# A change to a kernel

A Trainium2 kernel in raw Bass. Each change is traced through the code before it is run; then its result is given, and at the end why.

## The inputs

From the reference program:

~~~python
D_MODEL = 1024
BATCH = 1
SEQ = 1024
DEPTH = 2
DEC_BATCH = 1
DEC_SEQ = 256
PAST_LEN = 128
N_MIXERS = 2
N_CONV_LAYERS = (DEPTH + 1) // 2
N_ATTN_LAYERS = DEPTH // 2
CONV_WIDTH = 31
N_HEADS = 16
HEAD_DIM = D_MODEL // N_HEADS
N_KV_HEADS = 4
GROUP = N_HEADS // N_KV_HEADS
WINDOW = 128
BLOCK = 128
D_FF = 2752
FFN_CONV_WIDTH = 3
LN_EPS = 1e-5
NEG_BIG = -1e30
DEEPNORM_ALPHA = (2.0 * DEPTH) ** 0.25
DEEPNORM_BETA = (8.0 * DEPTH) ** -0.25
kernel_name = "hybrid_conformer_swa_convffn_encoder"
_drawn_inputs = setup_inputs
def setup_inputs(seed: int = 0) -> dict:
    key = jax.random.key(seed)
    ks = jax.random.split(key, 32)
    D, F, KVD = D_MODEL, D_FF, N_KV_HEADS * HEAD_DIM
    nA, nB = N_CONV_LAYERS, N_ATTN_LAYERS
    def nrm(k, shape, scale):
        return jax.random.normal(k, shape, jnp.float32) * scale
    def gain(k, shape):
        return 1.0 + nrm(k, shape, 0.02)
    beta = DEEPNORM_BETA
    w_k = nrm(ks[10], (nB, D, KVD), D ** -0.5)
    w_v = nrm(ks[11], (nB, D, KVD), D ** -0.5 * beta)
    return {
        "x_prompt": nrm(ks[0], (BATCH, SEQ, D), 1.0),
        "x_sample": nrm(ks[1], (DEC_BATCH, DEC_SEQ, D), 1.0),
        "conv_w_pw1": nrm(ks[2], (nA, D, 2 * D), D ** -0.5),
        "conv_b_pw1": nrm(ks[3], (nA, 2 * D), 0.02),
        "conv_w_dw": nrm(ks[4], (nA, CONV_WIDTH, D), CONV_WIDTH ** -0.5),
        "conv_b_dw": nrm(ks[5], (nA, D), 0.02),
        "conv_norm_g": gain(ks[6], (nA, D)),
        "conv_norm_b": nrm(ks[7], (nA, D), 0.02),
        "conv_w_pw2": nrm(ks[8], (nA, D, D), D ** -0.5 * beta),
        "conv_b_pw2": nrm(ks[9], (nA, D), 0.02),
        "attn_w_q": nrm(ks[12], (nB, D, N_HEADS * HEAD_DIM), D ** -0.5),
        "attn_w_kv": jnp.concatenate([w_k, w_v], axis=-1),
        "attn_w_o": nrm(ks[13], (nB, N_HEADS * HEAD_DIM, D), D ** -0.5 * beta),
        "attn_sink": nrm(ks[14], (nB, N_HEADS), 0.5),
        "ffn_w_up": nrm(ks[15], (DEPTH, D, 2 * F), D ** -0.5),
        "ffn_w_dw": nrm(ks[16], (DEPTH, FFN_CONV_WIDTH, 2 * F), FFN_CONV_WIDTH ** -0.5),
        "ffn_b_dw": nrm(ks[17], (DEPTH, 2 * F), 0.02),
        "ffn_w_down": nrm(ks[18], (DEPTH, F, D), F ** -0.5 * beta),
        "ln_mix_g": gain(ks[19], (DEPTH, D)),
        "ln_mix_b": nrm(ks[20], (DEPTH, D), 0.02),
        "ln_ffn_g": gain(ks[21], (DEPTH, D)),
        "ln_ffn_b": nrm(ks[22], (DEPTH, D), 0.02),
    }
def setup_inputs(seed=0):
    import zlib
    import numpy as np
    out = dict(_drawn_inputs(seed))
    spreads = {}
    factors = {'conv_b_pw1': 8.0,
     'conv_b_dw': 6.591,
     'conv_norm_g': 22.647,
     'conv_norm_b': 24.206,
     'conv_b_pw2': 21.607,
     'attn_sink': 8.0,
     'ffn_b_dw': 6.666}
    for name, (base, spread) in spreads.items():
        noise = np.random.default_rng([zlib.crc32(name.encode()), seed]).standard_normal(out[name].shape)
        drawn = base * np.exp(spread * noise) if base else spread * noise
        out[name] = __import__('jax').numpy.asarray(drawn.astype(out[name].dtype))
    for name, factor in factors.items():
        out[name] = (out[name] * factor).astype(out[name].dtype)
    return out
~~~

## The kernel

This version passes the check below. Parts that the changes do not touch are left out, as marked.

~~~python
from contextlib import ExitStack
import concourse.bass as bass
from concourse import mybir
F32 = mybir.dt.float32
F32R = mybir.dt.float32r
I32 = mybir.dt.int32
ALU = mybir.AluOpType
ACT = mybir.ActivationFunctionType
AX_X = mybir.AxisListType.X
P = 128
HALF = 512
RAW = 4
RING = 8
# ... lines 14 to 18 left out
    def one(self):
        self.n += 1
        return 1
    def now(self):
        return self.loop + self.n
    def rounds(self, engine, count, body, per_round):
        body(0, True)
        before = self.n
        with engine.Fori(1, count) as i:
            self.loop = i * per_round - per_round
            body(i, False)
        assert self.n == before + per_round, (self.n - before, per_round)
        self.n, self.loop = before + (count - 1) * per_round, 0
def trunk(nc, w, out_prompt, out_sample, residual_dram):
    D = w["x_prompt"].shape[2]
    S0, S1 = w["x_prompt"].shape[1], w["x_sample"].shape[1]
    T = S0 + S1
    TT = T // P
    KT = D // P
    T0 = S0 // P
    TAPS = w["conv_w_dw"].shape[1]
    PAD = TAPS // 2
    NKV = 4
    NH = w["attn_sink"].shape[1]
    GROUP = NH // NKV
    HD = D // NH
    KVD = NKV * HD
    F = w["ffn_w_down"].shape[1]
    FT = F // P
# ... lines 48 to 54 stand in the diff
    FAR = 1.0e35
    CHUNKS = [(0, HALF), (HALF, HALF), (S0, S1)]
    assert S0 == 2 * HALF and S1 <= HALF and FR == 64 and D == 2 * HALF and HD == 64
    GROUPS = (FT - 1) // 2
    assert 2 * GROUPS + 1 == FT and GROUPS % 2 == 0
    CONV_COLS = 2 * FT + 1
# ... lines 61 to 63 left out
    B_FFN0 = B_PW2 + 2 * KT
# ... lines 65 to 67 left out
    B_O = B_Q + KT * UNIT
    B_FFN1 = B_O + 2 * KT
    N_PIECES = B_FFN1 + N_FFN
    FFN_BASE = [B_FFN0, B_FFN1]
    with ExitStack() as ctx:
        def sb(name, shape, dt=F32, where=ctx):
            return where.enter_context(nc.sbuf_tensor(name, shape, dt))
        def sem(name):
            return ctx.enter_context(nc.semaphore(name))
        XH = sb("x_hi", [P, KT, T], F32R)
        XL = sb("x_lo", [P, KT, T], F32R)
        y = sb("y", [P, TT, D])
        raw = sb("raw_pieces", [P, RAW, HALF])
        WH = sb("w_hi", [P, RING, HALF], F32R)
        WL = sb("w_lo", [P, RING, HALF], F32R)
        ident = sb("ident", [P, P])
        ffn_tab = sb("ffn_conv_table", [P, DEPTH, 4, CONV_COLS])
        conv_tab = sb("conv_table", [P, KT, TAPS])
        chan = sb("channel_table", [P, 5 + 2 * NORMS, KT])
        stats = sb("stats", [P, 2, 2, 6])
        mv = sb("mean_var", [P, TT, 2])
        std = sb("std", [P, TT])
        rstd = sb("rstd", [P, TT])
# ... lines 91 to 93 left out
        with ExitStack() as a:
            WIDE = PAD + S0 + PAD + S1 + PAD
            glu = sb("glu", [P, 2, WIDE], where=a)
            glu_hi = sb("glu_hi", [P, WIDE], F32R, where=a)
            glu_lo = sb("glu_lo", [P, WIDE], F32R, where=a)
            acc = sb("conv_acc", [P, 2, S0 + PAD + S1], where=a)
# ... lines 100 to 105 stand in the diff
            ffn_rows = sb("ffn_rows", [CONV_COLS, DEPTH, 4, P], where=a)
            conv_rows = sb("conv_rows", [TAPS, D], where=a)
            chan_rows = sb("chan_rows", [(5 + 2 * NORMS) * KT, P], where=a)
            dist_i = sb("distance_int", [P, 3 * P], I32, where=a)
        with ExitStack() as a:
            gain = sb("gain_rows", [P, D], where=a)
            shift = sb("shift_rows", [P, D], where=a)
            HH = sb("h_hi", [P, 2, T], F32R, where=a)
            HL = sb("h_lo", [P, 2, T], F32R, where=a)
# ... lines 115 to 137 left out
        conv = y[:].rearrange("p t d -> p (t d)").rearrange("p (k t) -> p k t", k=KT)
        act_out = y[:, TT - 2:TT, :].rearrange("p b (k t) -> p b k t", t=P)
        q_sb = conv
        bank = [ctx.enter_context(nc.psum_tensor(f"bank{i}", [P, HALF], F32)) for i in range(8)]
# ... lines 142 to 148 left out
        pool_step = sem("pool_step")
        pool_passed = sem("pool_passed")
        tab_turned = sem("tables_turned")
        tab_kept = sem("tables_kept")
        vec_step = sem("vec_step")
        act_passed = sem("act_passed")
        turned = sem("tile_turned")
        turned_hi = sem("turned_hi")
        turned_lo = sem("turned_lo")
# ... lines 158 to 162 left out
        diag_ready = sem("diagonals_ready")
        taps_done = sem("taps_done")
        acc_ready = sem("acc_ready")
        conv_done = sem("conv_done")
# ... lines 167 to 177 left out
        gains_landed = sem("gains_landed")
        bias_landed = sem("bias_landed")
        ln_ready = sem("ln_ready")
        gained = sem("gained")
# ... lines 182 to 187 stand in the diff
        proj_done = sem("proj_done")
        proj_kept = sem("proj_kept")
        ffn_up = sem("ffn_up_done")
# ... lines 191 to 196 left out
        down_kept = sem("ffn_down_kept")
# ... lines 198 to 214 left out
        out_rows = [out_prompt[0, t * P:(t + 1) * P, :] for t in range(T0)] + \
                   [out_sample[0, t * P:(t + 1) * P, :] for t in range(TT - T0)]
        residual_rows = [residual_dram[t * P:(t + 1) * P, :] for t in range(TT)]
        def cols(t):
            return slice(t * P, (t + 1) * P)
# ... lines 220 to 225 left out
        def _(sp):
# ... lines 227 to 292 left out
            for n in range(2):
                for k in range(KT):
                    p = B_O + n * KT + k
                    slot_free(p)
                    for s in range(2):
                        sp.dma_start(raw[s * HD:(s + 1) * HD, p % RAW, :],
# ... lines 299 to 304 stand in the diff
            return range(max(lo, n - 1), min(hi, n + 2))
        KEYS_TO = [sum(len(key_blocks(n)) for n, _, _ in ATT[:i]) for i in range(len(ATT) + 1)]
# ... lines 307 to 318 stand in the diff
        H_CHUNK = [0 if (t + 1) * P < HALF else 1 if t < T0 else 2 for t in range(TT)]
        CONV_CHUNKS = [(0, HALF - 1, 0), (HALF - 1, HALF + 1, HALF - 1), (S0, S1, S0 + 1)]
        RAW_COL = [1, 1 + HALF, 1 + S0 + 1]
        def norm_vectors(ln):
# ... lines 323 to 341 left out
        END_ORDER_V = steps("add 0, add 1, add 2, add 3, stats 0, stats 1, norm 0, stats 2, norm 1, stats 3, "
                            "norm 2, add 4, add 5, norm 3, low 0, stats 4, low 1, stats 5, norm 4, low 2, "
                            "norm 5, low 3, add 6, add 7, stats 6, stats 7, norm 6, low 4, norm 7, low 5, "
                            "add 8, add 9, stats 8, stats 9, norm 8, low 6, norm 9, low 7, low 8, low 9")
        END_ORDER_S = steps("dev 0, dev 1, dev 2, dev 3, high 0, high 1, dev 4, high 2, dev 5, high 3, dev 6, "
                            "dev 7, k 0.0, high 4, high 5, dev 8, dev 9, k 1.0, high 6, high 7, v 0, v 1, "
                            "high 8, v 2, v 3, high 9, k 0.1, k 1.1, v 4, v 5, v 6, v 7, k 0.2, k 1.2, v 8, v 9")
# ... lines 349 to 357 stand in the diff
            pool.memset(ident[:], 0.0).then_inc(pool_step, step.one())
            pool.wait_ge(pool_step, step.now())
            pool.affine_select(out=ident[:], in_=ident[:], compare_op=ALU.not_equal, fill=1.0, base=0,
                               pattern=[[-1, P]], channel_multiplier=1).then_inc(consts_ready, 1)
            pool.memset(eps[:], EPS).then_inc(consts_ready, 1)
            def split(p, landed_value, used_value):
# ... lines 364 to 367 left out
                pool.tensor_copy(WH[:, p % RING, :], raw[:, p % RAW, :]).then_inc(piece_hi, 1)
# ... lines 369 to 384 left out
            def stretch(first, end):
                rounds = (end - first) // RING
                per = 16 * (RING // RAW) * transfers[first]
                if rounds > 1:
                    with pool.Fori(0, rounds) as i:
                        for p in range(first, first + RING):
                            split(p, i * per + landed(p), i * RING + p - RING + 1)
                            split_low(p, i * RING + p + 1)
                    first += rounds * RING
                for p in range(first, end):
                    split(p, landed(p), p - RING + 1)
                    split_low(p, p + 1)
            def normalise_half(i):
                nk, b = len(key_blocks(ATT[i][0])) * P, i % 3
                pool.wait_ge(recip_ready, i + 1)
                for r in range(GROUP // 2, GROUP):
# ... lines 401 to 408 stand in the diff
            for i in range(len(ATT)):
                if i < RING - 1:
# ... lines 411 to 419 stand in the diff
            def product(out, left, right, first, last, uses=0):
                mm = pe.matmul(out, left[0], right[0], start=first, stop=False)
                if owed[0]:
                    mm.then_inc(piece_used, 1)
                pe.matmul(out, left[0], right[1], start=False, stop=False)
                owed[0] = bool(uses)
                return pe.matmul(out, left[1], right[0], start=False, stop=last)
            def rounds(count, body):
                body(0, True)
                with pe.Fori(1, count) as i:
                    body(i, False)
# ... lines 431 to 467 left out
            def back_tile(t):
# ... lines 469 to 471 left out
                for k in range(KT):
                    mm = pe.transpose(bank[4 + 2 * (t % 2) + k // 4][:, cols(k % 4)], normed[:, t, cols(k)],
                                      ident[:])
                mm.then_inc(cn_turned, 1)
            def pair_chunk(p, left, right, c0, n, last_chunk, between={}):
                for b, q in ((left, p), (right, p + UNIT)):
                    for k in range(KT):
                        between.get(KT * (q > p) + k, lambda: None)()
# ... lines 480 to 496 stand in the diff
                for c in range(2):
                    for ch, (c0, n) in enumerate(CHUNKS):
                        s = 3 * c + ch
                        if first and c == 0:
                            pe.wait_ge(turned_lo, 2 * TILES_TO[ch])
# ... lines 502 to 505 left out
                        pair_chunk(B_PW1 + 4 * c, 2 * ch, 2 * ch + 1, c0, n, ch == 2).then_inc(pw1_done, 1)
                    if c == 1:
                        conv_taps(0, i, first)
# ... lines 509 to 515 stand in the diff
                    pe.wait_ge(ct_kept, t - 1)
                for k in range(KT):
                    mm = pe.transpose(bank[2 * (t % 2) + k // 4][:, cols(k % 4)], conv[:, k, cols(t)], ident[:])
                mm.then_inc(ct_turned, 1)
            def out_projection(base, use, between=None):
                norm = 2 * use
# ... lines 522 to 690 left out
        def _(act):
            def rounds(count, body):
                body(0, True)
                with act.Fori(1, count) as i:
                    body(i, False)
# ... lines 696 to 721 left out
            def scale_gains(ln):
                act.wait_ge(gains_landed, GAINS_BY[ln])
                for rows in (gain, shift):
                    ins = act.activation(rows[:], rows[:], ACT.Copy, scale=ALPHA)
                ins.then_inc(gains_ready, 1)
            def deviation(ln, t):
                act.wait_ge(var_ready, TT * ln + t + 1)
                act.activation(std[:, t:t + 1], mv[:, t, 1:2], ACT.Sqrt, bias=eps[:, 0:1]).then_inc(std_ready, 1)
            def keep_tile(ln, t):
                for half in range(2):
                    act.wait_ge(turned, 2 * (TT * (ln + 1) + t) + half + 1)
                    if half == 0 and t >= 2:
                        act.wait_ge(turned_lo, 2 * (TT * (ln + 1) + t - 1))
                    for k in range(4 * half, 4 * half + 4):
                        ins = act.activation(SCALED_TILE[ln][t % 2][:, k, :],
                                             bank[TURN_BANK[ln + 1][t] + half][:, cols(k % 4)],
# ... lines 738 to 747 stand in the diff
            for b in range(2 * TT):
                t, half = b // 2, b % 2
                act.wait_ge(turned, b + 1)
# ... lines 751 to 757 stand in the diff
                    for j in range(PE_TAPS):
                        ins = act.activation(diag[:, part, j, :], ident[:], ACT.Copy,
                                             scale=table[:, bass.ds(i * 2 + c, 1), j])
                ins.then_inc(diag_ready, 1)
            def keep_taps(c, i, first):
                for ch, (c0, n) in enumerate(CHUNKS):
# ... lines 764 to 768 left out
                    a0 = GLU_COL[ch] - PAD
                    act.activation(acc[:, c, a0:a0 + n], bank[6 + u % 2][:, 0:n], ACT.Identity,
                                   bias=chan[:, 0, bass.ds(i * 2 + c, 1)]).then_inc(acc_ready, 1)
            def pw1_round(i, first):
                for c in range(2):
# ... lines 774 to 782 left out
                    elif not first:
                        keep_taps(1, i - 1, False)
                    act.wait_ge(glu_done, i * 6 + 3 * c + 3)
# ... lines 786 to 791 stand in the diff
                for half in range(2):
                    ins = act.activation(normed[:, t, half * HALF:(half + 1) * HALF],
                                         bank[2 * (t % 2) + half][:], ACT.Copy)
                ins.then_inc(ct_kept, 1)
            act.wait_ge(conv_var, TT)
            act.activation(std[:, :], mv[:, :, 1], ACT.Sqrt, bias=eps[:, 0:1]).then_inc(conv_std, 1)
            for t in range(TT):
# ... lines 799 to 801 left out
                for k in range(KT):
                    ins = act.activation(act_out[:, t % 2, k, :], bank[4 + 2 * (t % 2) + k // 4][:, cols(k % 4)],
# ... lines 804 to 815 left out
            def ffn(layer, use):
                f0, _ = ffn_before(layer)
                def chunk(i, s, ch, first, narrow=False):
                    n, col = CHUNKS[ch][1], RAW_COL[ch]
                    act.wait_ge(ffn_up, f0 + s + 1 + i * 12)
                    if not first or s >= 3:
                        act.wait_ge(ffn_conv, f0 + s - (1 if ch == 0 else 2) + i * 12)
                    for part in range(1 if narrow else 2):
                        ins = act.activation(gu_raw[:, part, col:col + n], bank[2 * (s % 2) + part][:, 0:n],
                                             ACT.Copy)
                    ins.then_inc(ffn_raw, 1)
                    act.wait_ge(ffn_gc, f0 + s + 1 + i * 12)
                    n, rows = CONV_CHUNKS[ch][1], FR if narrow else P
                    act.activation(g_conv[0:rows, 0:n], g_conv[0:rows, 0:n], ACT.Silu).then_inc(ffn_silu, 1)
                def two_groups(i, first):
                    for s in range(12):
# ... lines 832 to 850 stand in the diff
                nonlocal unit
                act.wait_ge(qkv_done, unit + 1)
                act.activation(out, bank[2 + unit % 2][:, 0:n], ACT.Copy, scale=scale).then_inc(qkv_kept, 1)
                unit += 1
            for what, j in END_ORDER_S:
# ... lines 856 to 860 left out
                elif what == "k":
                    c0, n = CHUNKS[j[1]]
# ... lines 863 to 879 left out
            for i, (n, rr, par) in enumerate(ATT):
                for j in range(len(key_blocks(n))):
# ... lines 882 to 885 left out
                    act.activation(probsT[:, u % 2, :], bank[2 + j][:, :], ACT.Copy).then_inc(probs_T_kept, 1)
                act.wait_ge(av_done, KEYS_TO[i + 1])
                act.activation(XH[par * HD:(par + 1) * HD, GROUP * rr:GROUP * (rr + 1), cols(n)],
                               bank[5 + i % 2][0:HD, :].rearrange("p (k t) -> p k t", t=P), ACT.Copy
                               ).then_inc(av_hi, 1)
                if i + 3 < len(ATT):
                    exponentials(i + 3)
# ... lines 893 to 901 stand in the diff
            ffn(1, 3)
# ... lines 903 to 919 stand in the diff
                    dve.bn_stats(stats[:, t % 2, half, :], y[:, t, half * HALF:(half + 1) * HALF]
# ... lines 921 to 948 stand in the diff
            dve.wait_ge(tab_turned, 2)
            dve.tensor_copy(conv_tab[:].rearrange("p k t -> p (k t)"), bank[1][:, 0:KT * TAPS]).then_inc(tab_kept, 1)
            dve.wait_ge(tab_turned, 3)
# ... lines 952 to 988 stand in the diff
                    if not first:
                        dve.wait_ge(conv_done, i * 2 + c - 1)
                    for ch, (c0, n) in enumerate(CHUNKS):
                        s = 3 * c + ch
                        dve.wait_ge(sig_ready, i * 6 + s + 1)
                        dve.scalar_tensor_tensor(
# ... lines 995 to 997 left out
                            op0=ALU.add, op1=ALU.mult).then_inc(glu_done, 1)
                    if c == 1:
                        conv_taps(0, i, lambda: glu_low(1, i))
                    elif first:
# ... lines 1002 to 1009 stand in the diff
                    dve.bn_stats(stats[:, t % 2, half, :], normed[:, t, half * HALF:(half + 1) * HALF]
                                 ).then_inc(vec_step, vs.one())
                dve.wait_ge(vec_step, vs.now())
                dve.bn_aggr(mv[:, t, :], stats[:, t % 2, :, :]).then_inc(conv_var, 1)
            dve.wait_ge(conv_std, 1)
            dve.reciprocal(rstd[:], std[:]).then_inc(vec_step, vs.one())
            dve.wait_ge(vec_step, vs.now())
            dve.wait_ge(conv_var, TT)
            def silu_low(t):
                dve.wait_ge(silu_hi, t + 1)
                dve.tensor_tensor(XL[:, :, cols(t)], act_out[:, t % 2, :, :], XH[:, :, cols(t)].bitcast(F32),
                                  ALU.subtract).then_inc(silu_lo, 1)
# ... lines 1022 to 1031 left out
            def out_projection(use, ln):
                def add(n, t):
                    m, half = n * TT + t, slice(n * HALF, (n + 1) * HALF)
                    dve.wait_ge(proj_done, N_PROJ * use + m + 1)
                    dve.tensor_tensor(y[:, t, half], y[:, t, half], bank[t % 8][:], ALU.add
                                      ).then_inc(proj_kept, 1)
                for t in range(TT):
# ... lines 1039 to 1045 stand in the diff
                                                 in1=pw2_bias[:], op0=ALU.mult, op1=ALU.add
                                                 ).then_inc(vec_step, vs.one())
                        dve.wait_ge(vec_step, vs.now())
                    add(0, t)
                for what, t in PROJ_ORDER_V:
                    if what == "add":
                        add(1, t)
                    elif what == "stats":
                        norm_stats(ln, t, (proj_kept, N_PROJ * use + TT + t + 1))
# ... lines 1055 to 1061 stand in the diff
                for col in (0, 1 + S0, 1 + S0 + 1 + S1):
                    dve.memset(gu_raw[:, :, col:col + 1], 0.0).then_inc(vec_step, vs.one())
                dve.wait_ge(vec_step, vs.now())
                def conv3(out, part, ch, col, last_sem, rows=P):
                    _, n, a0 = CONV_CHUNKS[ch]
                    tab = lambda tap: ffn_tab[:, layer, tap, col]
                    dve.tensor_scalar(out[:, 0:n], gu_raw[:, part, a0:a0 + n], tab(0), tab(3), ALU.mult,
                                      ALU.add).then_inc(vec_step, vs.one())
                    for tap in (1, 2):
                        dve.wait_ge(vec_step, vs.now())
                        ins = dve.scalar_tensor_tensor(
                            out=out[:, 0:n], in0=gu_raw[:, part, a0 + tap:a0 + tap + n], scalar=tab(tap),
                            in1=out[:, 0:n], op0=ALU.mult, op1=ALU.add)
                        if tap == 1:
                            ins.then_inc(vec_step, vs.one())
                    ins.then_inc(last_sem, 1)
                def split_hidden(i, s, ch, slot, rows):
                    c0, n, _ = CONV_CHUNKS[ch]
                    dve.wait_ge(ffn_silu, f0 + s + 1 + i * 12)
                    dve.wait_ge(ffn_conv, f0 + s + 1 + i * 12)
                    u, hi, lo = u_conv[0:rows, 0:n], HH[0:rows, slot, c0:c0 + n], HL[0:rows, slot, c0:c0 + n]
                    dve.tensor_tensor(u, g_conv[0:rows, 0:n], u, ALU.mult).then_inc(vec_step, vs.one())
                    dve.wait_ge(vec_step, vs.now())
                    dve.tensor_copy(hi, u).then_inc(vec_step, vs.one())
# ... lines 1086 to 1095 stand in the diff
                def add_down(i, m, t, n):
                    dve.wait_ge(down_done, d0 + m + 1 + i * 40)
                    half = slice(n * HALF, (n + 1) * HALF)
                    dve.tensor_tensor(y[:, t, half], y[:, t, half], bank[4 + m % 4][:], ALU.add
# ... lines 1100 to 1115 stand in the diff
                for ch in range(3):
                    chunk(0, s + ch, ch, 0, FT - 1, d0 + 20 * GROUPS)
                for ch in range(3):
# ... lines 1119 to 1125 left out
                def last_add(t):
                    for n in range(2):
                        add_down(0, 20 * GROUPS + 2 * t + n, t, n)
                if layer + 1 < DEPTH:
                    for what, t in END_ORDER_V:
                        if what == "add":
                            last_add(t)
                        elif what == "stats":
                            norm_stats(use, t, (down_kept, d0 + 20 * GROUPS + 2 * t + 2))
# ... lines 1135 to 1148 stand in the diff
            dve.wait_ge(consts_ready, 3)
            dve.scalar_tensor_tensor(out=dist[:], in0=dist[:], scalar=-1.0, in1=dist[:], op0=ALU.mult,
                                     op1=ALU.max).then_inc(vec_step, vs.one())
            dve.wait_ge(vec_step, vs.now())
            def biased_scores(i):
                n, rr, par = ATT[i]
                kb = key_blocks(n)
                nk, d0, b = len(kb) * P, (kb[0] - n + 1) * P, i % 3
# ... lines 1157 to 1231 left out
~~~

## The check

Each version is built for the chip and then run in the instruction-level simulator with its race detector on. The run must end, and the outputs must be finite and agree with the reference within bounds. A version can fail by a data race, a semaphore race, a deadlock, NaN or inf, wrong values, a read of memory that it has not written, or a refusal by the build. The simulator fills memory that was never written with NaN and refuses most reads of bytes that still belong to an earlier tile. The race detector takes semaphore waits and drains, with what follows from them, as order. Queue order serves between TensorE's matmuls and transposes, except in the row-tile case below; on another engine it does not order a compute instruction's write after an earlier compute instruction's read, whatever the distance. It also counts as data races, when nothing orders them, two engines on one PSUM bank and 32-partition quadrant, reads included; two matmuls from different row tiles of one tiling mode into one bank and quadrant; and two Pool instructions in which different Q7 cores both read or both write the same 16 partitions, the cores being counted from each operand's start partition. A wait on an engine's compute instruction covers its earlier compute instructions. Most reads of SBUF or PSUM bytes last written under another tensor's name are refused, padding included.

## Change 1, to the kernel above

~~~diff
--- before.py
+++ after.py
@@ -48,7 +48,8 @@
     FR = F - FT * P
     DEPTH = w["ffn_w_up"].shape[0]
     NORMS = 2 * DEPTH - 1
-    PE_TAPS = 8
+    PE_TAPS = 9
+    MORE_TAPS = 13
     ALPHA = (2.0 * DEPTH) ** 0.25
     EPS = 1e-5
     SLOPES = [2.0 ** (-8.0 * (h + 1) / NH) for h in range(NH)]
@@ -100,6 +101,8 @@
             diag = sb("tap_diagonals", [P, 2, PE_TAPS, P], F32R, where=a)
             tap_hi = sb("tap_hi", [P, KT, PE_TAPS], F32R, where=a)
             tap_lo = sb("tap_lo", [P, KT, PE_TAPS], where=a)
+            more_hi = sb("more_tap_hi", [P, MORE_TAPS], F32R, where=a)
+            more_lo = sb("more_tap_lo", [P, MORE_TAPS], where=a)
         with ExitStack() as a:
             normed = sb("conv_normed", [P, TT, D], where=a)
         with ExitStack() as a:
@@ -182,6 +185,11 @@
         gains_ready = sem("gains_ready")
         res_step = sem("residual_step")
         residual_done = sem("residual_done")
+        residual_pool = sem("residual_pool")
+        mean_ready = sem("mean_ready")
+        out_normed = sem("out_normed")
+        out_gained = sem("out_gained")
+        out_ready = sem("out_ready")
         out_stored = sem("out_stored")
         res_stored = sem("residual_stored")
         res_landed = [sem(f"res_landed{i}") for i in range(TT)]
@@ -299,6 +307,10 @@
                                      o_rows[k // GROUP, s, k % GROUP, :, n * HALF:(n + 1) * HALF]
                                      ).then_inc(raw_landed[p % RAW], 16)
             ffn_pieces(1)
+            for t in range(TT):
+                sp.wait_ge(out_ready, t + 1)
+                sp.dma_start(out_rows[t], y[:, t, :]).then_inc(out_stored, 16)
+            sp.wait_ge(out_stored, 16 * TT)
         ATT = [(n, rr, par) for n in range(TT) for rr in range(2) for par in range(2)]
         def key_blocks(n):
             lo, hi = (0, T0) if n < T0 else (T0, TT)
@@ -307,12 +319,20 @@
         SCORE_BANKS = (0, 1, 7)
         N_TABLE_DMAS = 8 * DEPTH + 6 + 2 * NORMS
         V_TAPS = TAPS - PE_TAPS
+        def more_diag(j):
+            where = slice(None), j // TT, cols(j % TT)
+            return XH[where], XL[where]
         FT_ALL = FT + 1
         N_DOWN = 20 * (GROUPS + 1)
         N_PROJ = 2 * TT
         GAINS_BY = [32, 64, 96, 128]
         TURN_BANK = [[4, 6] * (TT // 2), [0, 2, 2, 4, 6] + [4, 6, 4, 6, 4], [0] * TT,
                      [0, 2, 2, 4, 6] + [4, 6, 4, 6, 4]]
+        RES_SPLIT = TT // 2
+        def RES_DONE(r, t):
+            if r != 1 and t >= RES_SPLIT:
+                return residual_pool, (TT - RES_SPLIT) * (r // 2) + t - RES_SPLIT + 1
+            return residual_done, [0, RES_SPLIT, RES_SPLIT + TT][r] + t + 1
         SCALED_TILE = [scaled_tile, scaled_end, scaled_tile]
         TILES_TO = [(c0 + n) // P for c0, n in CHUNKS]
         GLU_COL = [PAD, PAD + HALF, PAD + S0 + PAD]
@@ -349,9 +369,9 @@
         PROJ_ORDER_V = steps("add 0, add 1, add 2, add 3, stats 0, stats 1, norm 0, stats 2, norm 1, stats 3, "
                              "norm 2, norm 3, add 4, add 5, add 6, add 7, low 0, low 1, stats 4, low 2, "
                              "stats 5, norm 4, add 8, add 9, low 3, norm 5, stats 6, stats 7, norm 6, norm 7, "
-                             "low 4, stats 8, low 5, stats 9, norm 8, low 6, norm 9, low 7, low 8, low 9")
+                             "stats 8, low 4, stats 9, norm 8, norm 9, low 5, low 6, low 7, low 8, low 9")
         PROJ_ORDER_S = steps("dev 0, dev 1, dev 2, dev 3, high 0, high 1, dev 4, high 2, dev 5, high 3, dev 6, "
-                             "dev 7, high 4, dev 8, high 5, dev 9, high 6, high 7, high 8, high 9")
+                             "dev 7, dev 8, high 4, dev 9, high 5, high 6, high 7, high 8, high 9")
         @block.gpsimd
         def _(pool):
             step = Count()
@@ -401,8 +421,17 @@
                     ins = pool.tensor_scalar(probs[:, b, r, 0:nk], probs[:, b, r, 0:nk], srec[:, b, r:r + 1],
                                              None, ALU.mult)
                 ins.then_inc(probs_ready_pool, 1)
+            def pool_residual(r):
+                pool.wait_ge(gains_ready, r + 1)
+                pool.wait_ge(turned_lo, 2 * TT * (r + 2))
+                for t in range(RES_SPLIT, TT):
+                    pool.tensor_tensor(y[:, t, :], y[:, t, :], gain[:], ALU.mult).then_inc(pool_step, step.one())
+                    pool.wait_ge(pool_step, step.now())
+                    pool.tensor_tensor(y[:, t, :], y[:, t, :], shift[:], ALU.add).then_inc(residual_pool, 1)
             rest0, rest1 = (b + 12 * GROUPS + 4 for b in FFN_BASE)
-            stretch(RING, rest0)
+            stretch(RING, B_FFN0 + 12)
+            pool_residual(0)
+            stretch(B_FFN0 + 12, rest0)
             stretch(rest0, rest0 + 2)
             stretch(rest0 + 2, B_Q)
             stretch(B_Q, B_O)
@@ -411,9 +440,15 @@
                     stretch(B_O + i, B_O + i + 1)
                 normalise_half(i)
             stretch(B_O + RING - 1, B_FFN1)
-            stretch(B_FFN1, rest1)
+            stretch(B_FFN1, B_FFN1 + 12)
+            pool_residual(2)
+            stretch(B_FFN1 + 12, rest1)
             stretch(rest1, rest1 + 2)
             stretch(rest1 + 2, N_PIECES)
+            pool.wait_ge(gains_landed, GAINS_BY[3])
+            for t in range(TT):
+                pool.wait_ge(out_gained, t + 1)
+                pool.tensor_tensor(y[:, t, :], y[:, t, :], shift[:], ALU.add).then_inc(out_ready, 1)
         @block.tensor
         def _(pe):
             owed = [False]
@@ -480,17 +515,18 @@
                         mm = product(bank[b][:, 0:n], wblock(q, k), xpart(k, c0, n),
                                      k == 0, k == KT - 1, uses=last_chunk and k % 4 == 3)
                 return mm
-            def conv_taps(c, i, first):
-                pe.wait_ge(diag_ready, i * 2 + c + 1)
+            def conv_taps(c, i, first, more=0):
+                pe.wait_ge(diag_ready, i * 2 + c + (2 if more else 1))
                 pe.wait_ge(glu_lo_ready, i * 2 + c + 1)
                 for ch, (c0, n) in enumerate(CHUNKS):
                     u = 3 * c + ch
                     if not first or u >= 2:
                         pe.wait_ge(acc_ready, i * 6 + u - 1)
-                    for j in range(PE_TAPS):
+                    for j in range(-more, PE_TAPS):
                         at = GLU_COL[ch] - PAD + V_TAPS + j
-                        mm = product(bank[6 + u % 2][:, 0:n], (diag[:, 0, j, :], diag[:, 1, j, :]),
-                                     (glu_hi[:, at:at + n], glu_lo[:, at:at + n]), j == 0, j == PE_TAPS - 1)
+                        left = (diag[:, 0, j, :], diag[:, 1, j, :]) if j >= 0 else more_diag(more + j)
+                        mm = product(bank[6 + u % 2][:, 0:n], left, (glu_hi[:, at:at + n], glu_lo[:, at:at + n]),
+                                     j == -more, j == PE_TAPS - 1)
                     mm.then_inc(taps_done, 1)
             pe.wait_ge(tab_kept, 3)
             def pw1_round(i, first):
@@ -509,7 +545,7 @@
                     elif not first:
                         conv_taps(1, i - 1, False)
             rounds(KT // 2, pw1_round)
-            conv_taps(1, KT // 2 - 1, False)
+            conv_taps(1, KT // 2 - 1, False, more=MORE_TAPS)
             pe.wait_ge(conv_done, KT)
             for t in range(TT):
                 if t >= 2:
@@ -738,10 +774,6 @@
                                              ACT.Identity, scale=chan[:, 5 + 2 * ln, k:k + 1],
                                              bias=chan[:, 6 + 2 * ln, k:k + 1])
                 ins.then_inc(gained, 1)
-                act.wait_ge(gained, TT * ln + t + 1)
-                for half in range(2):
-                    k = slice(4 * half, 4 * half + 4)
-                    act.activation(XH[:, k, cols(t)], SCALED_TILE[ln][t % 2][:, k, :], ACT.Copy).then_inc(turned_hi, 1)
             def norm_after_projection(ln):
                 for what, t in PROJ_ORDER_S:
                     {"dev": deviation, "high": keep_tile}[what](ln, t)
@@ -751,7 +783,7 @@
                 act.activation(XH[:, 4 * half:4 * half + 4, cols(t)],
                                bank[TURN_BANK[0][t] + half][:].rearrange("p (k t) -> p k t", t=P), ACT.Copy
                                ).then_inc(turned_hi, 1)
-            act.wait_ge(tab_kept, 5)
+            act.wait_ge(tab_kept, 7)
             def diagonals(c, i):
                 act.sem_inc(act_passed, 1)
                 for part, table in enumerate((tap_hi[:].bitcast(F32), tap_lo[:])):
@@ -786,6 +818,10 @@
                     act.activation(glu_hi[:], glu[:, c, :], ACT.Copy).then_inc(glu_hi_ready, 1)
                     diagonals(c, i)
             rounds(KT // 2, pw1_round)
+            for part, table in enumerate((more_hi[:].bitcast(F32), more_lo[:])):
+                for j in range(MORE_TAPS):
+                    ins = act.activation(more_diag(j)[part], ident[:], ACT.Copy, scale=table[:, j:j + 1])
+            ins.then_inc(diag_ready, 1)
             keep_taps(1, KT // 2 - 1, False)
             for t in range(TT):
                 act.wait_ge(ct_turned, t + 1)
@@ -832,19 +868,19 @@
                         chunk(i, s, s % 3, first)
                 rounds(GROUPS // 2, two_groups)
                 if layer + 1 == DEPTH:
-                    act.wait_ge(residual_done, TT * use)
+                    act.wait_ge(*RES_DONE(2, RES_SPLIT - 1))
+                    act.wait_ge(*RES_DONE(2, TT - 1))
                     load_gains(use)
                 for s in range(6 * GROUPS, 6 * GROUPS + 6):
                     chunk(0, s, s % 3, False, narrow=s >= 6 * GROUPS + 3)
                 if layer + 1 == DEPTH:
-                    for t in range(TT):
-                        deviation(use, t)
+                    for t in range(TT + 1):
+                        if t < TT:
+                            deviation(use, t)
                         if t >= 1:
-                            act.wait_ge(ln_ready, TT * use + t)
-                            act.dma_start(out_rows[t - 1], y[:, t - 1, :]).then_inc(out_stored, 16)
-                    act.wait_ge(ln_ready, TT * use + TT)
-                    act.dma_start(out_rows[TT - 1], y[:, TT - 1, :]).then_inc(out_stored, 16)
-                    act.wait_ge(out_stored, 16 * TT)
+                            act.wait_ge(mean_ready, t)
+                            act.activation(y[:, t - 1, :], y[:, t - 1, :], ACT.Identity, bias=mv[:, t - 1, 0:1],
+                                           scale=rstd[:, t - 1:t]).then_inc(out_normed, 1)
             ffn(0, 1)
             unit = 0
             def keep(out, n, scale=1.0):
@@ -893,9 +929,10 @@
             act.wait_ge(av_lo, len(ATT))
             for t in range(TT):
                 act.dma_start(y[:, t, :], residual_rows[t]).then_inc(res_landed[t], 16)
+            act.wait_ge(*RES_DONE(0, TT - 1))
             load_gains(1)
             scale_gains(1)
-            act.wait_ge(residual_done, 2 * TT)
+            act.wait_ge(*RES_DONE(1, TT - 1))
             load_gains(2)
             scale_gains(2)
             norm_after_projection(2)
@@ -903,17 +940,13 @@
         @block.vector
         def _(dve):
             vs = Count()
-            def keep_lo(use, t):
-                for half in range(2):
-                    b = 2 * TT * use + 2 * t + half
-                    k = slice(4 * half, 4 * half + 4)
-                    if use == 0:
-                        whole = bank[TURN_BANK[0][t] + half][:].rearrange("p (k t) -> p k t", t=P)
-                    else:
-                        whole = SCALED_TILE[use - 1][t % 2][:, k, :]
-                    dve.wait_ge(turned_hi, b + 1)
-                    dve.tensor_tensor(XL[:, k, cols(t)], whole, XH[:, k, cols(t)].bitcast(F32), ALU.subtract
-                                      ).then_inc(turned_lo, 1)
+            def keep_split(use, t):
+                whole = SCALED_TILE[use - 1][t % 2]
+                dve.wait_ge(gained, TT * (use - 1) + t + 1)
+                dve.tensor_copy(XH[:, :, cols(t)], whole[:]).then_inc(vec_step, vs.one())
+                dve.wait_ge(vec_step, vs.now())
+                dve.tensor_tensor(XL[:, :, cols(t)], whole[:], XH[:, :, cols(t)].bitcast(F32), ALU.subtract
+                                  ).then_inc(turned_lo, 2)
             def norm_stats(ln, t, written):
                 dve.wait_ge(*written)
                 for half in range(2):
@@ -921,28 +954,27 @@
                                  ).then_inc(vec_step, vs.one())
                 dve.wait_ge(vec_step, vs.now())
                 dve.bn_aggr(mv[:, t, :], stats[:, t % 2, :, :]).then_inc(var_ready, 1)
-            def norm_apply(ln, t, last=False):
+            def inverse_deviation(ln, t):
                 dve.wait_ge(std_ready, TT * ln + t + 1)
                 dve.reciprocal(rstd[:, t:t + 1], std[:, t:t + 1]).then_inc(vec_step, vs.one())
                 dve.wait_ge(vec_step, vs.now())
                 dve.wait_ge(var_ready, TT * ln + t + 1)
-                ins = dve.tensor_scalar(y[:, t, :], y[:, t, :], mv[:, t, 0:1], rstd[:, t:t + 1], ALU.subtract,
-                                        ALU.mult)
-                if last:
-                    ins.then_inc(vec_step, vs.one())
-                    dve.wait_ge(gains_landed, GAINS_BY[ln])
-                    dve.wait_ge(vec_step, vs.now())
-                    dve.tensor_tensor(y[:, t, :], y[:, t, :], gain[:], ALU.mult).then_inc(vec_step, vs.one())
-                    dve.wait_ge(vec_step, vs.now())
-                    ins = dve.tensor_tensor(y[:, t, :], y[:, t, :], shift[:], ALU.add)
-                ins.then_inc(ln_ready, 1)
+            def norm_apply(ln, t):
+                inverse_deviation(ln, t)
+                dve.tensor_scalar(y[:, t, :], y[:, t, :], mv[:, t, 0:1], rstd[:, t:t + 1], ALU.subtract,
+                                  ALU.mult).then_inc(ln_ready, 1)
             def residual_tile(r, t):
                 dve.wait_ge(gains_ready, r + 1)
                 dve.tensor_tensor(y[:, t, :], y[:, t, :], gain[:], ALU.mult).then_inc(res_step, 1)
-                dve.wait_ge(res_step, TT * r + t + 1)
+                dve.wait_ge(res_step, RES_DONE(r, t)[1])
                 dve.tensor_tensor(y[:, t, :], y[:, t, :], shift[:], ALU.add).then_inc(residual_done, 1)
             for t in range(TT):
-                keep_lo(0, t)
+                for half in range(2):
+                    k = slice(4 * half, 4 * half + 4)
+                    dve.wait_ge(turned_hi, 2 * t + half + 1)
+                    dve.tensor_tensor(XL[:, k, cols(t)],
+                                      bank[TURN_BANK[0][t] + half][:].rearrange("p (k t) -> p k t", t=P),
+                                      XH[:, k, cols(t)].bitcast(F32), ALU.subtract).then_inc(turned_lo, 1)
             dve.wait_ge(tab_turned, 1)
             dve.tensor_copy(ffn_tab[:].rearrange("p l t c -> p (l t c)"), bank[0][:, 0:4 * DEPTH * CONV_COLS]
                             ).then_inc(tab_kept, 1)
@@ -952,37 +984,38 @@
             dve.tensor_copy(chan[:].rearrange("p v k -> p (v k)"), bank[2][:, 0:(5 + 2 * NORMS) * KT]
                             ).then_inc(tab_kept, 1)
             dve.wait_ge(tab_kept, 3)
+            more = conv_tab[:, KT - 1, V_TAPS - MORE_TAPS:V_TAPS]
             dve.tensor_copy(tap_hi[:], conv_tab[:, :, V_TAPS:TAPS]).then_inc(tab_kept, 1)
-            dve.wait_ge(tab_kept, 4)
+            dve.tensor_copy(more_hi[:], more).then_inc(tab_kept, 1)
+            dve.wait_ge(tab_kept, 5)
             dve.tensor_tensor(tap_lo[:], conv_tab[:, :, V_TAPS:TAPS], tap_hi[:].bitcast(F32), ALU.subtract
                               ).then_inc(tab_kept, 1)
+            dve.tensor_tensor(more_lo[:], more, more_hi[:].bitcast(F32), ALU.subtract).then_inc(tab_kept, 1)
             dve.wait_ge(consts_ready, 3)
             dve.memset(glu[:], 0.0).then_inc(vec_step, vs.one())
             dve.memset(acc[:], 0.0).then_inc(vec_step, vs.one())
             dve.wait_ge(vec_step, vs.now())
             dve.wait_ge(tab_kept, 5)
-            LONG = S0 + PAD + S1
             def glu_low(c, i):
                 dve.wait_ge(glu_hi_ready, i * 2 + c + 1)
                 dve.tensor_tensor(glu_lo[:], glu[:, c, :], glu_hi[:].bitcast(F32), ALU.subtract
                                   ).then_inc(glu_lo_ready, 1)
-            def conv_taps(c, i, between=lambda: None):
+            def conv_taps(c, i, between=lambda: None, taps=V_TAPS):
                 tap = lambda k: conv_tab[:, bass.ds(i * 2 + c, 1), k]
                 dve.wait_ge(acc_ready, i * 6 + 3 * c + 3)
-                for k in range(V_TAPS - 1):
-                    if k > 0:
-                        dve.wait_ge(vec_step, vs.now())
-                    dve.scalar_tensor_tensor(out=acc[:, c, :], in0=glu[:, c, k:k + LONG], scalar=tap(k),
-                                             in1=acc[:, c, :], op0=ALU.mult, op1=ALU.add
-                                             ).then_inc(vec_step, vs.one())
+                for k in range(taps):
+                    last = k == taps - 1
+                    for c0, n, a0 in ((0, S0, 0), (S0, S1, S0 + PAD)):
+                        if k > 0:
+                            dve.wait_ge(vec_step, vs.now() - (0 if last and c0 else 1))
+                        ins = dve.scalar_tensor_tensor(
+                            out=conv[:, bass.ds(i * 2 + c, 1), c0:c0 + n] if last else acc[:, c, a0:a0 + n],
+                            in0=glu[:, c, a0 + k:a0 + k + n], scalar=tap(k), in1=acc[:, c, a0:a0 + n],
+                            op0=ALU.mult, op1=ALU.add)
+                        if not last:
+                            ins.then_inc(vec_step, vs.one())
                     if k == 3:
                         between()
-                dve.wait_ge(vec_step, vs.now())
-                k = V_TAPS - 1
-                for c0, n, a0 in ((0, S0, 0), (S0, S1, S0 + PAD)):
-                    ins = dve.scalar_tensor_tensor(
-                        out=conv[:, bass.ds(i * 2 + c, 1), c0:c0 + n], in0=glu[:, c, a0 + k:a0 + k + n],
-                        scalar=tap(k), in1=acc[:, c, a0:a0 + n], op0=ALU.mult, op1=ALU.add)
                 ins.then_inc(conv_done, 1)
             def conv_round(i, first):
                 for c in range(2):
@@ -1002,8 +1035,8 @@
                         glu_low(0, 0)
                     else:
                         conv_taps(1, i - 1, lambda: glu_low(0, i))
-            vs.rounds(dve, KT // 2, conv_round, 2 * (V_TAPS - 1))
-            conv_taps(1, KT // 2 - 1)
+            vs.rounds(dve, KT // 2, conv_round, 2 * 2 * (V_TAPS - 1))
+            conv_taps(1, KT // 2 - 1, taps=V_TAPS - MORE_TAPS)
             for t in range(TT):
                 dve.wait_ge(ct_kept, t + 1)
                 for half in range(2):
@@ -1039,7 +1072,7 @@
                     dve.wait_ge(res_landed[t], 16 * (use + 1))
                     if use:
                         residual_tile(1, t)
-                        dve.wait_ge(residual_done, TT + t + 1)
+                        dve.wait_ge(*RES_DONE(1, t))
                     else:
                         dve.wait_ge(bias_landed, 16)
                         dve.scalar_tensor_tensor(out=y[:, t, :], in0=y[:, t, :], scalar=ALPHA,
@@ -1055,7 +1088,7 @@
                     elif what == "norm":
                         norm_apply(ln, t)
                     else:
-                        keep_lo(ln + 1, t)
+                        keep_split(ln + 1, t)
             def ffn(layer, use):
                 f0, d0 = ffn_before(layer)
                 dve.wait_ge(turned_lo, 2 * TT * (use + 1))
@@ -1086,10 +1119,11 @@
                     dve.wait_ge(vec_step, vs.now())
                     dve.tensor_tensor(lo, u, hi.bitcast(F32), ALU.subtract).then_inc(ffn_h, 1)
                     dve.wait_ge(ffn_h, f0 + s + 1 + i * 12)
-                def chunk(i, s, ch, slot, f, group_done):
+                def chunk(i, s, ch, slot, f, group_done, between=lambda: None):
                     dve.wait_ge(ffn_raw, f0 + s + 1 + i * 12)
                     conv3(g_conv, 0, ch, bass.ds(i * 4 + f, 1), ffn_gc)
                     conv3(u_conv, 1, ch, bass.ds(i * 4 + FT + f, 1), ffn_conv)
+                    between()
                     if group_done is not None:
                         dve.wait_ge(down_done, group_done)
                     split_hidden(i, s, ch, slot, P)
@@ -1100,16 +1134,22 @@
                                       ).then_inc(down_kept, 1)
                 def two_groups(i, first):
                     for g in range(2):
+                        def first_adds():
+                            for t in range(2):
+                                add_down(i, 20 * g + t, t, 0)
                         for f in range(2):
                             for ch in range(3):
                                 done = None if first and g == 0 else d0 + 20 * g + i * 40
-                                chunk(i, 6 * g + 3 * f + ch, ch, f, 2 * g + f, done)
                                 if first and g == 0 and 3 * f + ch > 0:
-                                    for t in (2 * (3 * f + ch) - 2, 2 * (3 * f + ch) - 1):
-                                        residual_tile(use - 1, t)
-                                        dve.wait_ge(residual_done, TT * (use - 1) + t + 1)
+                                    residual_tile(use - 1, 3 * f + ch - 1)
+                                if first and g == 0 and 3 * f + ch == 5:
+                                    dve.wait_ge(*RES_DONE(use - 1, 1))
+                                chunk(i, 6 * g + 3 * f + ch, ch, f, 2 * g + f, done,
+                                      first_adds if 3 * f + ch == 5 else lambda: None)
                         for n in range(2):
-                            for t in range(TT):
+                            for t in range(2 if n == 0 else 0, TT):
+                                if first and g == 0 and n == 0:
+                                    dve.wait_ge(*RES_DONE(use - 1, t))
                                 add_down(i, 20 * g + TT * n + t, t, n)
                 vs.rounds(dve, GROUPS // 2, two_groups, 72)
                 s = 6 * GROUPS
@@ -1135,14 +1175,22 @@
                         elif what == "norm":
                             norm_apply(use, t)
                         else:
-                            keep_lo(use + 1, t)
+                            keep_split(use + 1, t)
                 else:
-                    for t in range(TT):
-                        last_add(t)
-                        norm_stats(use, t, (down_kept, d0 + 20 * GROUPS + 2 * t + 2))
-                        if t >= 1:
-                            norm_apply(use, t - 1, last=True)
-                    norm_apply(use, TT - 1, last=True)
+                    for t in range(TT + 2):
+                        if t < TT:
+                            last_add(t)
+                            norm_stats(use, t, (down_kept, d0 + 20 * GROUPS + 2 * t + 2))
+                        if 1 <= t <= TT:
+                            inverse_deviation(use, t - 1)
+                            dve.scalar_tensor_tensor(out=mv[:, t - 1, 0:1], in0=mv[:, t - 1, 0:1], scalar=-1.0,
+                                                     in1=rstd[:, t - 1:t], op0=ALU.mult, op1=ALU.mult
+                                                     ).then_inc(mean_ready, 1)
+                        if t >= 2:
+                            dve.wait_ge(out_normed, t - 1)
+                            dve.wait_ge(gains_landed, GAINS_BY[use])
+                            dve.tensor_tensor(y[:, t - 2, :], y[:, t - 2, :], gain[:], ALU.mult
+                                              ).then_inc(out_gained, 1)
             out_projection(0, 0)
             ffn(0, 1)
             dve.wait_ge(tables_landed, 16 * N_TABLE_DMAS)
~~~

### Trace

1. Diff in order.
   - `PE_TAPS` becomes 9, `MORE_TAPS` is 13; new tensors `more_hi`, `more_lo`.
   - Five new semaphores. SP now issues the output DMAs.
   - `more_diag` places diagonals in XH/XL; `RES_DONE` renumbers the residual semaphores; `PROJ_ORDER_V/S` are reordered.
   - Pool gains `pool_residual`, split stretches and the final shift add.
   - PE `conv_taps` takes `more`. ACT drops its XH split, adds the extra diagonals and normalises the last layer.
   - DVE: `keep_split`, `inverse_deviation`, two-segment `conv_taps`, fewer residual tiles, early `first_adds`, a new tail.

2. Space. `diag` grows by 2·128·4 = 1024 bytes, the tap tables by 64, `more_*` adds 104: 1192 in total. The printed persistent tensors come to 167328 bytes (XH, XL, y 40960 each; raw 8192; WH, WL 16384 each; small tables 3488). The first scope is glu 10600, hi and lo 10600, acc 10360, diag 9216, taps 576, more 104: 41456. The sum is 208784 against about 208 KiB = 212992 by the Trainium skill's SBUF page. Lines 91 to 93 and 115 to 137 are left out, so the exact total cannot be formed.

3. Tap arithmetic. V_TAPS = 31 − 9 = 22. For block 7, PE runs j = −13..8 at offset 22 + j, taps 9..30. `more` is `conv_tab[:, KT-1, 9:22]`, and `more_diag(more + j)` begins at index 0 for tap 9. DVE runs `taps=V_TAPS - MORE_TAPS` = 9, taps 0..8. All 31 taps occur once; start and stop are at j == -13 and j == 8.

4. Who writes `more_hi`, `more_lo`? DVE: tab_kept goes 4 (tap_hi), 5 (more_hi), 6, 7. The low parts wait 5, and ACT waits 7. Each is written before its first read under its own name.

5. Is XH free when ACT writes diagonals? Block j fills `XH[:, j//10, cols(j%10)]`, so k = 0 all tiles and k = 1 tiles 0..2. ACT's last round waited `glu_done` 18 + 3 + 3 = 24. DVE's GLU waits sig_ready 24, which depends on the last `pw1_done`. PE's reads of XH and XL are therefore complete. PE waits `diag_ready` 3·2 + 1 + 2 = 9: eight from `diagonals`, one new. The later overwrite by silu follows conv_done 8, cn_turned and so on. Closed.

6. DVE segments. k=0 gives counts 1 and 2. k=1 segment 0 waits now−1 = 1, increments to 3; segment 1 waits 2. At the last k, with n counted, segment 0 waits n−1 and does not increment, and segment 1 waits n − 0. Each wait names precisely its own segment's predecessor. A steady round has two calls of 2·21 = 42 increments, 84, equal to `2 * 2 * (V_TAPS - 1)`. The segments acc 0..1023 and 1039.. match ACT's `a0`. No count is off.

7. `keep_split` replaces ACT's XH write. It waits gained TT·(use−1)+t+1, copies, waits vec_step, subtracts and adds 2 to turned_lo. Does PE still read the old XH column? gained follows the transpose of y tile t, which follows `ln_ready`, which follows that tile's matmuls. ACT's reuse of the scaled tile waits turned_lo up to tile t−2, even values, so a step of 2 meets it. A PE wait on turned_hi beyond 20 would hang, but PE's turning lines are left out; the printed PE waits use turned_lo.

8. Order lists by hand. Projection: DVE's low 0 needs high 0, which follows dev 3, which needs stats 3, already issued. low 2 needs high 2 after dev 4; stats 4 precedes it. low 3 needs high 3 after dev 5; stats 5 precedes it. low 4 needs high 4 after dev 8; stats 8 precedes it. norm 9 needs dev 9 after high 4, which needs low 2 only. No cycle. `stats[t % 2]` reuse is covered, because the intervening tile's vec_step wait covers the older bn_aggr.

9. Residual numbers. residual_done: r=0 1..5, r=1 6..15, r=2 16..20. residual_pool: 1..5, then 6..10. `res_step` grows identically, 5, 15, 20. Pool waits gains_ready r+1 and turned_lo 40 or 80 (20 per use, four uses), so y's readers are done. Pool's two operations per tile have a pool_step wait between them, as the GPSIMD page of the Trainium skill asks of dependent Pool instructions when cores differ. ACT reloads the gain rows after RES_DONE(0, 9) = pool 5, after residual_done 15, then after 20 and pool 10. DVE's own r=0 reads precede much later FFN work that ACT has waited for.

10. Can Pool's pause hang the FFN? Pool splits pieces up to B_FFN0+11 first; these need pieces 0..3 of the group used, which needs chunks 0..2 of f=0. DVE's chunks there do only tiles 0..4 itself and wait nothing from Pool. `add_down` for t ≥ 5 waits residual_pool, and Pool by then needs only turned_lo and gains_ready. The new stretches stay within old ones, so `transfers` stays uniform; 112 remaining pieces make 14 rounds.

11. `first_adds` waits for down_done of tiles 0 and 1 before chunk 5's `split_hidden`. Can PE produce them? H_CHUNK of tiles 0, 1 is 0, whose hidden values came from s=0 and s=3, finished on DVE earlier. Chunk 5's raw copy precedes the wait. After a layer's first group, down banks 4 and 5 need only earlier adds. PE's own wait is in left-out lines; the per-tile H_CHUNK table points to a per-chunk wait, and a wait for the full group would hang. Add order stays m = 0, 1, 2.., and the loop starts at 2 for n == 0. For the first group, tiles 0, 1 are covered by RES_DONE(use-1, 1). The 72 count is unchanged, since neither path uses vec_step.

12. Tail. DVE at t: stats t, then rstd and −mean·rstd for t−1 with mean_ready. ACT issues dev t, then waits mean_ready t and writes y·rstd + bias in place, legal pointer operands in SBUF. DVE at t waits out_normed t−1, needing only dev t−1 and mean_ready t−1. Pool waits out_gained and gains_landed 128, then SP waits out_ready. ACT's overwrite of y follows bn_stats through mean_ready. The chain has no loop; SP ends on 160 from its own DMAs.

13. Forecast. No printed line opens a race or a wrong value. The riskiest new access is ACT writing diagonals into XH/XL, closed by `act.wait_ge(glu_done, i * 6 + 3 * c + 3)` at 24. The residual doubts are PE's left-out waits and a modest space margin. A pass is expected.

Verdict before the run: it passes the check (chance of passing: 77 in 100).

### Result

The version passed the check.

## Why change 1 passed

A near version failed with a data race:

~~~text
RaceCondition: Single-core race (core 0)
READ(conv_acc) without proper synchronization with prior op WRITE(conv_acc) which is DVE instruction #77, but this READ is only synchronized with DVE instructions through #76.
[cut]
~~~

From that version to this one (the hunks that bear on the fault; 10 others are left out):

~~~diff
--- before.py
+++ after.py
@@ -991,8 +1005,8 @@
                 dve.wait_ge(acc_ready, i * 6 + 3 * c + 3)
                 for k in range(taps):
+                    last = k == taps - 1
                     for c0, n, a0 in ((0, S0, 0), (S0, S1, S0 + PAD)):
                         if k > 0:
-                            dve.wait_ge(vec_step, vs.now() - 1)
-                        last = k == taps - 1
+                            dve.wait_ge(vec_step, vs.now() - (0 if last and c0 else 1))
                         ins = dve.scalar_tensor_tensor(
                             out=conv[:, bass.ds(i * 2 + c, 1), c0:c0 + n] if last else acc[:, c, a0:a0 + n],
~~~

The easiest place to break was the last tap of DVE's `conv_taps`. Each tap now runs as two segments; before the last tap both update `acc` in place, and the last tap reads `acc` and writes `conv`. Before the last tap each operation adds one to `vec_step`, so `vs.now() - 1` names the segment's own operation of the previous tap.

On the last tap neither segment adds to `vec_step`. With 22 taps, the earlier 21 leave the count at 42 relative to the call. Segment 0 needs 41, its own tap-20 write, and `vs.now() - 1` gives that. Segment 1 needs 42, but `now()` has not moved, so `vs.now() - 1` still gives 41.

The near version waited `vs.now() - 1` for both. Its message, "READ(conv_acc)" against a write by "DVE instruction #77" while synchronized "only ... through #76", matches a wait exactly one short. The message names no segment, but in the printed lines only segment 1's last-tap wait is one short, so the pair is segment 1's last-tap read and its own previous write.

`dve.wait_ge(vec_step, vs.now() - (0 if last and c0 else 1))` closes it, also for the 9-tap call, where 16 is needed.

The deciding rule comes from the check: semaphore waits and drains count as order, DVE queue order does not. The Trainium skill's VectorE page says DRAIN does not make a same-engine read-after-write safe, but measured one intervening DVE op as removing the stale read. Here segment 0's last operation intervenes, so harm on a chip is not shown (not run).

The trace in hindsight. Step 6 decided it: "segment 1 waits n − 0" is the line that the near version lacked, and its 42 and 84 recount correctly.

Step 8 is false in "which needs low 2 only": `high 4` also waits `turned` for tile 4, hence the transposes after `norm 4`. That comes earlier in DVE's list than `norm 9`, as do `add 9` and `low 3`, for which PE also waits before those transposes, so the conclusion stands.

Steps 5, 7, 10 and 11 leaned on left-out lines: the producers of `sig_ready`, PE's possible `turned_hi` waits, the piece accounting and PE's down-projection waits. The pass settles that none of them hangs or races in this simulator run, and that the space suffices for the build. Step 13 named the XH/XL diagonals as riskiest; the near run points to the last-tap wait instead.

To carry over. When a chain of in-place DVE operations is split into interleaved segments with waits relative to a running count, recount the wait of each segment in the trip whose operations stop incrementing that count.
